# One attention layer and one recurrent layer, each with gated FFN

A Trainium2 kernel in Tile, and a series of changes to it. Each change is traced through the code, then its result is given.

The kernel keeps 256 tokens feature-major in SBUF and multiplies them by weight tiles that `chunk()` streams in the sequence listed in `order`; each weight is split into `hi` and `lo` float32r parts, so that TensorE adds up the product in PSUM in several passes. Every `step()` in a projection advances `clock` and runs at most one due closure from `waiting`, so norm, attention and recurrence work is interleaved with the projections in a fixed order. TensorE follows the order of the code, while ScalarE, VectorE and GpSimd are scheduled from tracked dependencies, and `table_op` chains the table-bound activations in code order. The recurrent layer holds a current block and a next block: the next block's convolution inputs are projected while the gates, decays and scans of the current one run at the offsets in `WHEN` or `WHEN_LAST`. Pools `ap` and `rp` hold the layer-specific tiles in turn, beside `cst`, `wp`, `xp` and `tp`, which stay open.

## The inputs

The reference program's inputs, by name, type and shape:

~~~text
x: float32 [1, 256, 2048]
norm_mix: float32 [2, 2048]
norm_ffn: float32 [2, 2048]
attn_w_qkv: float32 [1, 2048, 3072]
attn_q_gain: float32 [1, 128]
attn_k_gain: float32 [1, 128]
attn_w_o: float32 [1, 2048, 2048]
rnn_w_in: float32 [1, 2048, 4096]
rnn_conv_w: float32 [1, 4, 2048]
rnn_conv_b: float32 [1, 2048]
rnn_w_a: float32 [1, 2, 8, 256, 256]
rnn_b_a: float32 [1, 2, 2048]
rnn_w_i: float32 [1, 2, 8, 256, 256]
rnn_b_i: float32 [1, 2, 2048]
rnn_lambda: float32 [1, 2, 2048]
rnn_w_out: float32 [1, 2048, 2048]
ffn_w_gate: float32 [2, 2048, 5632]
ffn_w_up: float32 [2, 2048, 5632]
ffn_w_down: float32 [2, 5632, 2048]
~~~

## The kernel

This version passes the check below.

~~~python
from contextlib import ExitStack
from functools import partial
import numpy as np
import concourse.bacc as bacc
import concourse.bass as bass
import concourse.tile as tile
from concourse import mybir
from concourse._compat import with_exitstack
from concourse.bass_utils import run_bass_kernel_spmd
F32 = mybir.dt.float32
F32R = mybir.dt.float32r
AF = mybir.ActivationFunctionType
ALU = mybir.AluOpType
AX = mybir.AxisListType
P = 128
S = 256
D = 2048
KT = D // P
NQ = 16
NKV = 4
GROUP = NQ // NKV
NBLK = 8
DFF = 5632
PARTS = [16, 14, 14]
HALF = 8
COMMON = {"ss", "sq", "nv", "nr", "rsq_t", "fg", "fu"}
EPS = 1e-6
LRU_C = 8.0
GRID_W = 64
GELU_C = 0.7978845608028654
WHEN = (8, 12, 18, 22, 26, 30, 34, 38, 44, 47, 50, 53, 66, 68, 70)
WHEN_LAST = (7, 10, 14, 17, 19, 20, 21, 22, 24, 25, 26, 27, 33, 34, 35)
PK = {}
_o = 0
for _n, _w in (
    ("norm_mix", 32), ("norm_ffn", 32), ("conv_w", 64), ("conv_b", 16),
    ("b_a", 32), ("b_i", 32), ("lam", 32), ("gains", 4),
):
    PK[_n] = _o
    _o += _w
PKW = _o
@with_exitstack
def trunk(ctx, tc, w, out):
    nc = tc.nc
    act, dve, pool, pe, sync = nc.scalar, nc.vector, nc.gpsimd, nc.tensor, nc.sync
    cst = ctx.enter_context(tc.tile_pool(name="cst", bufs=1))
    wp = ctx.enter_context(tc.tile_pool(name="wp", bufs=3))
    xp = ctx.enter_context(tc.tile_pool(name="xp", bufs=16))
    tp = ctx.enter_context(tc.tile_pool(name="tp", bufs=2))
    scope = [tp]
    ps_a = ctx.enter_context(tc.tile_pool(name="ps_a", bufs=4, space=bass.MemoryType.PSUM))
    ps_m = ctx.enter_context(tc.tile_pool(name="ps_m", bufs=4, space=bass.MemoryType.PSUM))
    uid = [0]
    def nm(s):
        uid[0] += 1
        return f"{s}_{uid[0]}"
    def tmp(tag, shape=(P, S), dt=F32, bufs=2):
        pl = tp if tag in COMMON else scope[-1]
        return pl.tile(list(shape), dt, tag=tag, name=nm(tag), bufs=bufs)
    def load_w(src, kt, pieces=1):
        parts = []
        for a in range(0, kt, HALF):
            n = min(HALF, kt - a)
            raw = wp.tile([P, HALF, P], F32, tag="raw", name=nm("raw"), bufs=6)
            hi = wp.tile([P, HALF, P], F32R, tag="hi", name=nm("hi"), bufs=5)
            lo = wp.tile([P, HALF, P], F32R, tag="lo", name=nm("lo"), bufs=5)
            for i in range(0, n, n // pieces):
                sl = slice(i, i + n // pieces)
                if pieces > 1:
                    k = (a + i) // 4
                    sync.dma_start(out=xq[k], in_=w["x"][:, 4 * k : 4 * k + 4, :])
                sync.dma_start(out=raw[:, sl, :], in_=src[:, a + i : a + sl.stop, :])
                act.copy(hi[:, sl, :], raw[:, sl, :])
                dve.tensor_tensor(lo[:, sl, :], raw[:, sl, :], hi[:, sl, :].bitcast(F32), ALU.subtract)
            parts += [(hi[:, i, :], lo[:, i, :]) for i in range(n)]
        return parts
    order = [(w["w_qkv"][h % 24], KT) for h in range(NQ, NQ + 24)]
    order += [(w["w_o"][j], KT) for j in range(KT)]
    def ffn_order(l):
        at = np.cumsum([0] + PARTS)
        units = [[(w[f"w_{m}{l}"][i], KT) for m in ("gate", "up")] for i in range(at[-1])]
        seq = units[: at[1]]
        for p, n in enumerate(PARTS):
            more = units[at[p + 1] : at[p + 2]] if p + 1 < len(PARTS) else []
            seq += more[:1] + [[(w[f"w_down{l}_{p}"][j], n) for j in range(KT)]] + more[1:]
        return sum(seq, [])
    order += ffn_order(0)
    for b in range(-1, NBLK):
        xin = range(2 * b + 2, 2 * b + 4) if b + 1 < NBLK else []
        yin = range(KT + 2 * b, KT + 2 * b + 2) if b >= 0 else []
        order += [(w["w_in"][c], KT) for c in (*xin, *yin)]
    order += [(w["w_out"][j], KT) for j in range(KT)]
    order += ffn_order(1)
    loaded = []
    taken = [0]
    def chunk(ahead=1):
        n = taken[0]
        taken[0] += 1
        while len(loaded) < min(n + 1 + ahead, len(order)):
            loaded.append(load_w(*order[len(loaded)], pieces=1 if loaded else 2))
        got, loaded[n] = loaded[n], None
        return got
    clock = [0]
    waiting = []
    def later(delay, fn):
        waiting.append((clock[0] + delay, fn))
    def step():
        clock[0] += 1
        due = [i for i, (t, _) in enumerate(waiting) if t <= clock[0]]
        if due:
            waiting.pop(due[0])[1]()
    def flush():
        while waiting:
            waiting.pop(0)[1]()
    def new_acc():
        return ps_a.tile([P, 2 * S], F32, tag="acc", name=nm("acc"))
    def blocks(acc, wt, xs, k0, k1):
        for k in range(k0, k1):
            hi, lo = wt[k]
            pe.matmul(acc, hi, xs[k], start=(k == 0), stop=False)
            pe.matmul(acc[:, S:], lo, xs[k][:, :S], start=False, stop=(k == len(wt) - 1))
            step()
    def project(wt, xs):
        acc = new_acc()
        blocks(acc, wt, xs, 0, len(wt))
        return acc
    def project_sum(wt, xs):
        acc = new_acc()[:, :S]
        for k, (hi, lo) in enumerate(wt):
            pe.matmul(acc, hi, xs[k][:, :S], start=(k == 0), stop=False)
            pe.matmul(acc, hi, xs[k][:, S:], start=False, stop=False)
            pe.matmul(acc, lo, xs[k][:, :S], start=False, stop=(k == len(wt) - 1))
            step()
        return acc
    def evac(acc, tag):
        t = tmp(tag)
        act.copy(t, acc[:, S:])
        dve.tensor_tensor(t, acc[:, :S], t, ALU.add)
        return t
    def split(dst, src):
        dve.tensor_copy(dst[:, :S], src)
        dve.tensor_tensor(dst[:, S:], src, dst[:, :S].bitcast(F32), ALU.subtract)
    xq = [cst.tile([P, 4, S], F32, tag=f"x{k}", name=f"x{k}") for k in range(KT // 4)]
    x_sb = [xq[k // 4][:, k % 4, :] for k in range(KT)]
    pk = cst.tile([P, PKW], F32, tag="pk", name="pk")
    at = ctx.enter_context(ExitStack())
    ap = at.enter_context(tc.tile_pool(name="ap", bufs=2))
    scope.append(ap)
    cn = ap.tile([P, 2 * S + 2 * P], F32, tag="cn", name="cn", bufs=1)
    ones = cst.tile([P, P], F32, tag="ones", name="ones")
    eps_t = cst.tile([P, 1], F32, tag="eps", name="eps_t")
    act.dma_start(out=pk, in_=w["pk"])
    pool.memset(ones, 1.0)
    pool.memset(eps_t, EPS)
    rope_c, rope_s = cn[:, :S], cn[:, S : 2 * S]
    ident, perm = cn[:, 2 * S : 2 * S + P], cn[:, 2 * S + P :]
    def col(name, i):
        o = PK[name] + i
        return pk[:, o : o + 1]
    class Norm:
        def __init__(self, gname, gofs):
            self.g = (gname, gofs)
            self.xs = []
            self.ss = tmp("ss", bufs=1)
        def add(self, k):
            self.scale(k)
            self.square(k, pool)
        def scale(self, k):
            g = col(self.g[0], self.g[1] + k)
            t = xp.tile([P, 2 * S], F32R, tag="xg", name=nm("xg"), bufs=16)
            act.activation(t[:, :S], x_sb[k], AF.Copy, scale=g)
            dve.scalar_tensor_tensor(t[:, S:], x_sb[k], g, t[:, :S].bitcast(F32), ALU.mult, ALU.subtract)
            self.xs.append(t)
        def square(self, k, eng):
            sq = self.ss if k == 0 else tmp("sq", bufs=4)
            if eng is act:
                act.activation(sq, x_sb[k], AF.Square)
            else:
                eng.tensor_tensor(sq, x_sb[k], x_sb[k], ALU.mult)
            if k:
                pool.tensor_tensor(self.ss, self.ss, sq, ALU.add)
        def finish_later(self):
            later(10, self.finish)
        def finish(self):
            pst = ps_m.tile([P, 2 * S], F32, tag="pm", name=nm("pm"))
            pe.matmul(pst[:, :S], ones, self.ss, start=True, stop=True)
            self.v = tmp("nv", bufs=1)
            dve.tensor_scalar(self.v, pst[:, :S], 1.0 / D, EPS, ALU.mult, ALU.add)
            self.r = rsqrt(self.v, "nr")
    def rsqrt(v, tag):
        r = tmp(tag)
        t = tmp("rsq_t")
        table_act(t, v, AF.Ln)
        table_act(r, t, AF.Exp, scale=-0.5)
        dve.tensor_tensor(t, v, r, ALU.mult)
        dve.scalar_tensor_tensor(t, t, -0.5, r, ALU.mult, ALU.mult)
        dve.scalar_tensor_tensor(r, t, 1.5, r, ALU.add, ALU.mult)
        return r
    def add_residual(j, acc, norm):
        dve.tensor_tensor(x_sb[j], x_sb[j], acc[:, :S], ALU.add)
        dve.tensor_tensor(x_sb[j], x_sb[j], acc[:, S:], ALU.add)
        if norm is not None:
            norm.add(j)
    prev = [None]
    def table_op(i):
        if prev[0] is not None:
            tc.add_manual_dep(
                i.ins, prev[0].ins.name,
                mybir.DependencyInfo(mybir.DependencyClass.NoSync, mybir.DependencyReason.DATA),
                reason="activation tables",
            )
        prev[0] = i
    def table_act(*a, **k):
        table_op(act.activation(*a, **k))
    def ln_exp_tables():
        table_op(act.preload_act_table_set("natural_log_exp_and_others"))
    ln_exp_tables()
    n0 = Norm("norm_mix", 0)
    first = chunk(0)
    for k in range(KT):
        n0.scale(k)
    for k in range(KT):
        n0.square(k, act if k % 2 else pool)
    act.dma_start(out=cn, in_=w["cn"])
    eb = ap.tile([P, S], F32, tag="eb", name="eb", bufs=1)
    def first_rms():
        n0.finish()
        dve.tensor_scalar(eb, n0.v, EPS, None, ALU.mult)
    acc0 = project(first, n0.xs)
    later(20, first_rms)
    rope = []
    for i, sc in ((0, float(P) ** -0.5), (2, 1.0)):
        c = ap.tile([P, S], F32, tag=f"rc{i}", name=f"rc{i}", bufs=1)
        s = ap.tile([P, S], F32, tag=f"rs{i}", name=f"rs{i}", bufs=1)
        dve.tensor_scalar(c, rope_c, col("gains", i), sc, ALU.mult, ALU.mult)
        dve.tensor_scalar(s, rope_s, col("gains", i + 1), sc, ALU.mult, ALU.mult)
        rope.append((c, s))
    def head_norm_rope(acc, tabs, dst, then=None, delay=6):
        c, s = tabs
        y = evac(acc, "hy")
        sq = tmp("hsq")
        act.activation(sq, y, AF.Square)
        a = tmp("ha")
        pool.tensor_tensor(a, y, c, ALU.mult)
        def stage():
            pst = ps_m.tile([P, 2 * S], F32, tag="pm", name=nm("pm"))
            pe.matmul(pst[:, :S], ones, sq, start=True, stop=True)
            pe.matmul(pst[:, S:], perm, y, start=True, stop=True)
            v = tmp("hv")
            dve.scalar_tensor_tensor(v, pst[:, :S], 1.0 / P, eb, ALU.mult, ALU.add)
            f = rsqrt(v, "hf")
            b = tmp("hb")
            dve.tensor_tensor(b, pst[:, S:], s, ALU.mult)
            pool.tensor_tensor(a, a, b, ALU.add)
            dve.tensor_tensor(dst, a, f, ALU.mult)
            if then:
                later(14, then)
        later(delay, stage)
    kT = [ap.tile([P, S], F32, tag=f"kT{h}", name=f"kT{h}", bufs=1) for h in range(NKV)]
    vt = [ap.tile([P, 2, P], F32, tag=f"vt{h}", name=f"vt{h}", bufs=1) for h in range(NKV)]
    for h in range(NKV):
        acc = project(chunk(), n0.xs) if h else acc0
        head_norm_rope(acc, rope[1], kT[h], delay=10 if h else 24)
    lam = pk[:, PK["lam"] : PK["lam"] + 32]
    cs = cst.tile([P, 32], F32, tag="cs", name="cs")
    ncs = cst.tile([P, 32], F32, tag="ncs", name="ncs")
    e, s, s2, q = (tmp(f"lr{i}", (P, 32), bufs=1) for i in range(4))
    dve.tensor_scalar(s, lam, -1.0, None, ALU.mult)
    dve.tensor_tensor(e, lam, s, ALU.max)
    table_act(e, e, AF.Exp, scale=-1.0)
    dve.tensor_scalar(s2, e, 2.0, None, ALU.add)
    dve.reciprocal(s2, s2)
    dve.tensor_tensor(e, e, s2, ALU.mult)
    dve.tensor_tensor(s2, e, e, ALU.mult)
    dve.tensor_scalar(q, s2, 2.0 / 15.0, 2.0 / 13.0, ALU.mult, ALU.add)
    for d in (11, 9, 7, 5, 3, 1):
        dve.tensor_tensor(q, q, s2, ALU.mult)
        dve.tensor_scalar(q, q, 2.0 / d, None, ALU.add)
    dve.tensor_tensor(q, q, e, ALU.mult)
    dve.scalar_tensor_tensor(q, s, 0.0, q, ALU.max, ALU.add)
    dve.tensor_scalar(cs, q, LRU_C, None, ALU.mult)
    dve.tensor_scalar(ncs, q, -LRU_C, None, ALU.mult)
    def value(h, acc):
        t = evac(acc, "hy")
        dve.tensor_tensor(t, t, n0.r, ALU.mult)
        def stage():
            pst = ps_m.tile([P, 2 * S], F32, tag="pm", name=nm("pm"))
            for a in range(2):
                pe.transpose(pst[:, a * P : (a + 1) * P], t[:, a * P : (a + 1) * P], ident)
            act.copy(vt[h][:].rearrange("p a d -> p (a d)"), pst[:, :S])
        later(9, stage)
    for h in range(NKV):
        value(h, project(chunk(), n0.xs))
    def attend(h, acc, dst):
        q = tmp("hq")
        g = h // GROUP
        def scores():
            sc = ps_m.tile([P, 2, S], F32, tag="pm", name=nm("pm"))
            for a in range(2):
                pe.matmul(sc[:, a, :], q[:, a * P : (a + 1) * P], kT[g], start=True, stop=True)
            mx = tmp("mx", (P, 2))
            dve.tensor_reduce(mx, sc, AX.X, ALU.max, negate=True)
            pr = tmp("pr", (P, 2, S))
            sm = tmp("sm", (P, 2))
            for a in range(2):
                table_act(pr[:, a, :], sc[:, a, :], AF.Exp, bias=mx[:, a : a + 1], accum_out=sm[:, a : a + 1])
            rs = tmp("rs", (P, 2))
            dve.reciprocal(rs, sm)
            for a in range(2):
                dve.tensor_scalar(pr[:, a, :], pr[:, a, :], rs[:, a : a + 1], None, ALU.mult)
            def turn():
                pt = ps_m.tile([P, 2, S], F32, tag="pm", name=nm("pm"))
                for b in range(2):
                    for a in range(2):
                        pe.transpose(pt[:, b, a * P : (a + 1) * P], pr[:, a, b * P : (b + 1) * P], ident)
                pT = tmp("pT", (P, 2, S))
                act.copy(pT, pt)
                def values():
                    po = ps_m.tile([P, 2 * S], F32, tag="pm", name=nm("pm"))
                    for b in range(2):
                        pe.matmul(po[:, :S], vt[g][:, b, :], pT[:, b, :], start=(b == 0), stop=(b == 1))
                    split(dst, po[:, :S])
                later(6, values)
            later(11, turn)
        head_norm_rope(acc, rope[0], q, scores)
    def act_tile():
        return xp.tile([P, 2 * S], F32R, tag="act", name=nm("act"), bufs=18)
    o_t = [act_tile() for _ in range(NQ)]
    for h in range(NQ):
        attend(h, project(chunk(h < NQ - 1), n0.xs), o_t[h])
    nf = Norm("norm_ffn", 0)
    head = [(new_acc(), chunk(1 - j)) for j in range(2)]
    for acc, wt in head:
        blocks(acc, wt, o_t, 0, 12)
    flush()
    at.close()
    scope.pop()
    for j in range(KT):
        if j < 2:
            acc, wt = head[j]
            blocks(acc, wt, o_t, 12, KT)
        else:
            acc = project(chunk(), o_t)
        add_residual(j, acc, nf)
    nf.finish_later()
    def ffn(l, norm, nxt):
        def unit(i, last=False):
            g = evac(project(chunk(), norm.xs), "fg")
            dve.tensor_tensor(g, g, norm.r, ALU.mult)
            table_act(g, g, AF.Silu)
            pool.tensor_tensor(g, g, norm.r, ALU.mult)
            if last:
                u = tmp("fu")
                dve.tensor_tensor(u, project_sum(chunk(), norm.xs), g, ALU.mult)
            else:
                u = evac(project(chunk(), norm.xs), "fu")
                dve.tensor_tensor(u, u, g, ALU.mult)
            h = act_tile()
            split(h, u)
            return h
        bounds = np.cumsum([0] + PARTS)
        hid = [unit(i) for i in range(PARTS[0])]
        for p, n in enumerate(PARTS):
            last = p == len(PARTS) - 1
            cur = hid
            hid = [] if last else [unit(bounds[p + 1])]
            for j in range(KT):
                if last and j == KT - 1:
                    dve.tensor_tensor(x_sb[j], x_sb[j], project_sum(chunk(), cur), ALU.add)
                    if nxt is not None:
                        nxt.add(j)
                else:
                    add_residual(j, project(chunk(), cur), nxt if last else None)
                if last and nxt is None:
                    sync.dma_start(out=out[:, j, :], in_=x_sb[j])
            if not last:
                hid += [unit(i, i == DFF // P - 1) for i in range(bounds[p + 1] + 1, bounds[p + 2])]
        if nxt is not None:
            nxt.finish_later()
    nr = Norm("norm_mix", KT)
    ffn(0, nf, nr)
    rt = ctx.enter_context(ExitStack())
    scope.append(rt.enter_context(tc.tile_pool(name="rp", bufs=2)))
    def conv_branch(ct):
        acc = project_sum(chunk(), nr.xs)
        b = tmp("cb", (P, S + 4))
        pool.memset(b[:, 0:2], 0.0)
        pool.memset(b[:, S + 2 : S + 4], 0.0)
        dve.tensor_tensor(b[:, 2 : S + 2], acc, nr.r, ALU.mult)
        xc = tmp("xc", bufs=4)
        act.activation(xc, b[:, 0:S], AF.Identity, bias=col("conv_b", ct), scale=col("conv_w", ct))
        for k in range(1, 4):
            dve.scalar_tensor_tensor(xc, b[:, k : k + S], col("conv_w", KT * k + ct), xc, ALU.mult, ALU.add)
        xs = tmp("xs", (P, 2 * S), F32R, bufs=4)
        split(xs, xc)
        return xc, xs
    def gelu_branch(ct, eng):
        acc = project_sum(chunk(), nr.xs)
        y = tmp("fg")
        dve.tensor_tensor(y, acc, nr.r, ALU.mult)
        t = tmp("fu")
        eng.tensor_tensor(t, y, y, ALU.mult)
        eng.tensor_scalar(t, t, 0.044715, 1.0, ALU.mult, ALU.add)
        eng.tensor_tensor(t, t, y, ALU.mult)
        return y, t
    def load_gates(b, g):
        raw = tmp("graw", (P, 4, P), bufs=2)
        hi = tmp("ghi", (P, 4, P), F32R, bufs=2)
        lo = tmp("glo", (P, 4, P), F32R, bufs=2)
        sync.dma_start(out=raw, in_=w["w_gates"][b, :, 4 * g : 4 * g + 4, :])
        act.copy(hi, raw)
        pool.tensor_tensor(lo, raw, hi[:].bitcast(F32), ALU.subtract)
        return hi, lo
    class Block:
        def __init__(self, b):
            self.b = b
            self.eng = pool if b < NBLK - 1 else dve
            self.gw = {}
            self.xcs, self.ys, self.gls = [], [], []
            self.gate, self.th, self.hs = {}, {}, {}
        def load(self, i):
            self.gw[i] = load_gates(self.b, i)
        def gelu(self):
            for y, t in self.ys:
                table_act(t, t, AF.Tanh, scale=GELU_C)
                gl = tmp("gl")
                self.eng.tensor_scalar(t, t, 0.5, 0.5, ALU.mult, ALU.add)
                self.eng.tensor_tensor(gl, y, t, ALU.mult)
                self.gls.append(gl)
        def gates(self, g):
            b = self.b
            hi, lo = self.gw[g]
            pst = ps_m.tile([P, 2 * S], F32, tag="pm", name=nm("pm"))
            for j in range(2):
                o = pst[:, j * S : (j + 1) * S]
                for k in range(2):
                    m = 2 * k + j
                    x = self.xcs[k][1]
                    pe.matmul(o, hi[:, m, :], x[:, :S], start=(k == 0), stop=False)
                    pe.matmul(o, hi[:, m, :], x[:, S:], start=False, stop=False)
                    pe.matmul(o, lo[:, m, :], x[:, :S], start=False, stop=(k == 1))
            if g < 2:
                self.load(g + 2)
            for j in range(2):
                bias = col("b_a" if g < 2 else "b_i", (g % 2) * KT + 2 * b + j)
                sg = tmp(f"sg{g}")
                table_act(sg, pst[:, j * S : (j + 1) * S], AF.Sigmoid, bias=bias)
                if g >= 2:
                    pool.tensor_tensor(sg, sg, self.xcs[j][0], ALU.mult)
                else:
                    self.th[g, j] = tmp("th", bufs=4)
                    c = g * KT + 2 * b + j
                    table_act(self.th[g, j], sg, AF.Tanh, scale=cs[:, c : c + 1])
                self.gate[g, j] = sg
        def decay(self, d, j):
            a, th, c = self.gate[d, j], self.th[d, j], d * KT + 2 * self.b + j
            table_act(a, a, AF.Exp, scale=ncs[:, c : c + 1])
            q = tmp("sq", bufs=4)
            self.eng.tensor_tensor(q, a, a, ALU.mult)
            dve.scalar_tensor_tensor(th, q, 1.0, th, ALU.add, ALU.mult)
        def scan(self, d, j):
            a, th = self.gate[d, j], self.th[d, j]
            table_act(th, th, AF.Sqrt)
            dve.tensor_tensor(th, th, self.gate[2 + d, j], ALU.mult)
            h = tmp("h", bufs=4)
            if d == 0:
                dve.tensor_tensor_scan(h, a, th, 0.0, ALU.mult, ALU.add)
            else:
                dve.tensor_tensor_scan(h[:, ::-1], a[:, ::-1], th[:, ::-1], 0.0, ALU.mult, ALU.add)
                self.eng.tensor_tensor(self.hs[j], self.hs[j], h, ALU.add)
            self.hs.setdefault(j, h)
        def finish(self, j):
            h = self.hs[j]
            self.eng.tensor_tensor(h, h, self.gls[j], ALU.mult)
            split(g_t[2 * self.b + j], h)
    g_t = [act_tile() for _ in range(KT)]
    units = [(d, j) for j in range(2) for d in range(2)]
    blk = nxt = None
    for b in range(-1, NBLK):
        blk, nxt = nxt, Block(b + 1) if b + 1 < NBLK else None
        if blk:
            work = [partial(blk.gates, g) for g in range(4)]
            work += [partial(blk.decay, *u) for u in units]
            work += [partial(blk.scan, *u) for u in units]
            work += [blk.gelu] + [partial(blk.finish, j) for j in range(2)]
            when = WHEN if nxt else WHEN_LAST
            for t, fn in zip(when, work):
                later(t, fn)
        if nxt:
            nxt.xcs = [conv_branch(2 * b + 2 + i) for i in range(2)]
            for g in range(2):
                later(WHEN[2 + g] + 1 - 2 * KT if blk else 0, partial(nxt.load, g))
        if blk:
            blk.ys = [gelu_branch(2 * b + i, blk.eng) for i in range(2)]
    nf = Norm("norm_ffn", KT)
    head = [(new_acc(), chunk(1 - j)) for j in range(2)]
    for acc, wt in head:
        blocks(acc, wt, g_t, 0, KT - 2)
    flush()
    rt.close()
    scope.pop()
    for j in range(KT):
        if j < 2:
            acc, wt = head[j]
            blocks(acc, wt, g_t, KT - 2, KT)
        else:
            acc = project(chunk(), g_t)
        add_residual(j, acc, nf)
    nf.finish_later()
    ffn(1, nf, None)
def _tiles(a):
    k, n = a.shape
    return np.ascontiguousarray(a.reshape(k // P, P, n // P, P).transpose(2, 1, 0, 3))
def _feat(a):
    return a.reshape(-1, P).T
def _consts():
    f = np.float32
    nf = P // 4
    freqs = f(10000.0) ** (-np.arange(nf, dtype=f) / f(nf))
    p = np.arange(P)
    t = np.arange(S)
    axis, half, fr = p // 64, (p % 64) // 32, freqs[p % 32]
    pos = np.where(axis[:, None] == 0, (t // GRID_W)[None, :], (t % GRID_W)[None, :]).astype(f)
    ang = pos * fr[:, None]
    sgn = np.where(half == 0, f(-1.0), f(1.0))[:, None]
    eye = np.eye(P, dtype=f)
    return np.ascontiguousarray(np.concatenate([np.cos(ang), np.sin(ang) * sgn, eye, eye[p ^ 32]], 1).astype(f))
def kernel(**inp):
    inp = {k: np.asarray(v) for k, v in inp.items()}
    swap = np.arange(P) ^ 32
    gq, gk = inp["attn_q_gain"][0], inp["attn_k_gain"][0]
    pk = np.concatenate(
        [
            _feat(inp["norm_mix"]), _feat(inp["norm_ffn"]), _feat(inp["rnn_conv_w"][0]),
            _feat(inp["rnn_conv_b"][0]), _feat(inp["rnn_b_a"][0]), _feat(inp["rnn_b_i"][0]),
            _feat(inp["rnn_lambda"][0]), np.stack([gq, gq[swap], gk, gk[swap]], 1),
        ],
        1,
    )
    arr = {
        "x": np.ascontiguousarray(inp["x"][0].reshape(S, KT, P).transpose(2, 1, 0)),
        "pk": np.ascontiguousarray(pk),
        "cn": _consts(),
        "w_qkv": _tiles(inp["attn_w_qkv"][0]),
        "w_o": _tiles(inp["attn_w_o"][0]),
        "w_in": _tiles(inp["rnn_w_in"][0]),
        "w_out": _tiles(inp["rnn_w_out"][0]),
    }
    gates = np.concatenate([inp["rnn_w_a"][0], inp["rnn_w_i"][0]], 0)
    gates = gates.reshape(4, NBLK, 2, P, 2, P).transpose(1, 3, 0, 2, 4, 5)
    arr["w_gates"] = np.ascontiguousarray(gates).reshape(NBLK, P, 16, P)
    for l in range(2):
        arr[f"w_gate{l}"] = _tiles(inp["ffn_w_gate"][l])
        arr[f"w_up{l}"] = _tiles(inp["ffn_w_up"][l])
        r0 = 0
        for p, n in enumerate(PARTS):
            arr[f"w_down{l}_{p}"] = _tiles(inp["ffn_w_down"][l][r0 * P : (r0 + n) * P])
            r0 += n
    nc = bacc.Bacc("TRN2", target_bir_lowering=False, num_devices=1)
    w = {n: nc.dram_tensor(f"in_{n}_dram", a.shape, F32, kind="ExternalInput").ap() for n, a in arr.items()}
    out = nc.dram_tensor("out_0_dram", (P, KT, S), F32, kind="ExternalOutput").ap()
    with tile.TileContext(nc, schedule_with_timeline_sim=True) as tc:
        with tc.manual_schedule(engines={mybir.EngineType.PE}):
            trunk(tc, w, out)
    r = run_bass_kernel_spmd(nc, [{f"in_{n}_dram": a for n, a in arr.items()}], core_ids=[0])
    got = np.asarray(r.results[0]["out_0_dram"])
    return np.ascontiguousarray(got.transpose(2, 1, 0)).reshape(1, S, D)
~~~

## The check

Each version is built for the chip and then run in the instruction-level simulator with its race detector on. The run must end, and the outputs must be finite and agree with the reference within bounds. A version can fail by a data race (a PSUM bank conflict among them), a semaphore race, a deadlock, NaN or inf, wrong values, a read of memory that it has not written, or a refusal by the build. The simulator fills memory that was never written with NaN and refuses most reads of bytes that still belong to an earlier tile. Tile gives a tile its slot at its first write; tiles of one tag take their slots in the order in which the code first writes them, while other ready work may be reordered; a deadlock over slots is found when the kernel is built.

## Change 1, to the kernel above

~~~diff
--- before.py
+++ after.py
@@ -28,8 +28,8 @@
 LRU_C = 8.0
 GRID_W = 64
 GELU_C = 0.7978845608028654
-WHEN = (8, 12, 18, 22, 26, 30, 34, 38, 44, 47, 50, 53, 66, 68, 70)
-WHEN_LAST = (7, 10, 14, 17, 19, 20, 21, 22, 24, 25, 26, 27, 33, 34, 35)
+WHEN = (20, 24, 33, 37, 42, 46, 50, 54, 66, 67, 69, 71, 73)
+WHEN_LAST = (11, 14, 20, 23, 27, 28, 29, 30, 33, 34, 35, 36, 37)
 PK = {}
 _o = 0
 for _n, _w in (
@@ -85,10 +85,8 @@
             seq += more[:1] + [[(w[f"w_down{l}_{p}"][j], n) for j in range(KT)]] + more[1:]
         return sum(seq, [])
     order += ffn_order(0)
-    for b in range(-1, NBLK):
-        xin = range(2 * b + 2, 2 * b + 4) if b + 1 < NBLK else []
-        yin = range(KT + 2 * b, KT + 2 * b + 2) if b >= 0 else []
-        order += [(w["w_in"][c], KT) for c in (*xin, *yin)]
+    for b in range(NBLK):
+        order += [(w["w_in"][k + 2 * b + i], KT) for k in (0, KT) for i in range(2)]
     order += [(w["w_out"][j], KT) for j in range(KT)]
     order += ffn_order(1)
     loaded = []
@@ -180,7 +178,7 @@
             if k:
                 pool.tensor_tensor(self.ss, self.ss, sq, ALU.add)
         def finish_later(self):
-            later(10, self.finish)
+            later(5, self.finish)
         def finish(self):
             pst = ps_m.tile([P, 2 * S], F32, tag="pm", name=nm("pm"))
             pe.matmul(pst[:, :S], ones, self.ss, start=True, stop=True)
@@ -455,35 +453,35 @@
         def decay(self, d, j):
             a, th, c = self.gate[d, j], self.th[d, j], d * KT + 2 * self.b + j
             table_act(a, a, AF.Exp, scale=ncs[:, c : c + 1])
-            q = tmp("sq", bufs=4)
+            q = tmp("aq")
             self.eng.tensor_tensor(q, a, a, ALU.mult)
             dve.scalar_tensor_tensor(th, q, 1.0, th, ALU.add, ALU.mult)
         def scan(self, d, j):
             a, th = self.gate[d, j], self.th[d, j]
             table_act(th, th, AF.Sqrt)
             dve.tensor_tensor(th, th, self.gate[2 + d, j], ALU.mult)
-            h = tmp("h", bufs=4)
+            h = tmp("h")
             if d == 0:
                 dve.tensor_tensor_scan(h, a, th, 0.0, ALU.mult, ALU.add)
             else:
                 dve.tensor_tensor_scan(h[:, ::-1], a[:, ::-1], th[:, ::-1], 0.0, ALU.mult, ALU.add)
-                self.eng.tensor_tensor(self.hs[j], self.hs[j], h, ALU.add)
-            self.hs.setdefault(j, h)
-        def finish(self, j):
-            h = self.hs[j]
-            self.eng.tensor_tensor(h, h, self.gls[j], ALU.mult)
-            split(g_t[2 * self.b + j], h)
+            self.hs[d] = h
+            if d == 1:
+                h = self.hs[0]
+                self.eng.tensor_tensor(h, h, self.hs[1], ALU.add)
+                self.eng.tensor_tensor(h, h, self.gls[j], ALU.mult)
+                split(g_t[2 * self.b + j], h)
     g_t = [act_tile() for _ in range(KT)]
     units = [(d, j) for j in range(2) for d in range(2)]
     blk = nxt = None
     for b in range(-1, NBLK):
         blk, nxt = nxt, Block(b + 1) if b + 1 < NBLK else None
         if blk:
+            when = WHEN if nxt else WHEN_LAST
             work = [partial(blk.gates, g) for g in range(4)]
             work += [partial(blk.decay, *u) for u in units]
+            work += [blk.gelu]
             work += [partial(blk.scan, *u) for u in units]
-            work += [blk.gelu] + [partial(blk.finish, j) for j in range(2)]
-            when = WHEN if nxt else WHEN_LAST
             for t, fn in zip(when, work):
                 later(t, fn)
         if nxt:
~~~

The change reorders the `w_in` entries of `order` block by block, shortens the `finish_later` delay, moves `gelu` ahead of the scans under new `WHEN` tables, and folds `finish` into `scan` with two `h` slots. Two things are to be checked: whether the `w_in` entries stand in the order in which `conv_branch` and `gelu_branch` call `chunk()`, and whether `self.gls[j]` exists when `scan(1, j)` reads it.

The new `order` lists columns 2b, 2b+1, 16+2b, 17+2b of `w_in` for each `b`, so this part begins 0, 1, 16, 17, 2, 3, 18, 19. `chunk()` hands entries out by the counter `taken[0]` alone. The loop, which still starts at `b = -1`, calls `conv_branch` for 0 and 1, then `conv_branch` for 2 and 3, then `gelu_branch` for 0 and 1. The third and fourth calls want columns 2 and 3 and receive 16 and 17; the fifth and sixth want 16 and 17 and receive 2 and 3. The swap repeats through `b = 6`, and only the first two and last two of the 32 calls match.

`blk.ys` is set after 64 steps, `gelu` is due at 66, and `scan(1, 0)` and `scan(1, 1)` at 69 and 73. In the last block these are 32, 33, 35 and 37, so `self.gls[j]` exists each time.

All `w_in` entries have 16 tiles of one shape, so nothing in the build objects. Twenty-eight projections use the wrong weights, and the output is finite but wrong.

Verdict: it gives wrong values.

Result: the version gave wrong values.

~~~text
output 0 (1, 256, 2048): relative error 1.160e+00 (under 2e-2 is asked for); farthest at (0, 31, 106): 21.770668029785156 for -44.016807556152344
~~~

## Change 2, to the kernel above

~~~diff
--- before.py
+++ after.py
@@ -28,8 +28,9 @@
 LRU_C = 8.0
 GRID_W = 64
 GELU_C = 0.7978845608028654
-WHEN = (8, 12, 18, 22, 26, 30, 34, 38, 44, 47, 50, 53, 66, 68, 70)
-WHEN_LAST = (7, 10, 14, 17, 19, 20, 21, 22, 24, 25, 26, 27, 33, 34, 35)
+GB = 2
+WHEN = (20, 23, 24, 36, 39, 42, 46, 50, 54, 66, 67, 69, 71, 73)
+WHEN_LAST = (11, 13, 14, 22, 24, 27, 28, 29, 30, 33, 34, 35, 36, 37)
 PK = {}
 _o = 0
 for _n, _w in (
@@ -394,27 +395,26 @@
         xs = tmp("xs", (P, 2 * S), F32R, bufs=4)
         split(xs, xc)
         return xc, xs
-    def gelu_branch(ct, eng):
+    def gelu_branch(ct):
         acc = project_sum(chunk(), nr.xs)
         y = tmp("fg")
         dve.tensor_tensor(y, acc, nr.r, ALU.mult)
         t = tmp("fu")
-        eng.tensor_tensor(t, y, y, ALU.mult)
-        eng.tensor_scalar(t, t, 0.044715, 1.0, ALU.mult, ALU.add)
-        eng.tensor_tensor(t, t, y, ALU.mult)
+        pool.tensor_tensor(t, y, y, ALU.mult)
+        pool.tensor_scalar(t, t, 0.044715, 1.0, ALU.mult, ALU.add)
+        pool.tensor_tensor(t, t, y, ALU.mult)
         return y, t
-    def load_gates(b, g):
-        raw = tmp("graw", (P, 4, P), bufs=2)
-        hi = tmp("ghi", (P, 4, P), F32R, bufs=2)
-        lo = tmp("glo", (P, 4, P), F32R, bufs=2)
-        sync.dma_start(out=raw, in_=w["w_gates"][b, :, 4 * g : 4 * g + 4, :])
+    def load_gates(b, i):
+        raw = tmp("graw", (P, HALF, P), bufs=1)
+        hi = tmp("ghi", (P, HALF, P), F32R, bufs=GB)
+        lo = tmp("glo", (P, HALF, P), F32R, bufs=GB)
+        sync.dma_start(out=raw, in_=w["w_gates"][b, :, HALF * i : HALF * i + HALF, :])
         act.copy(hi, raw)
         pool.tensor_tensor(lo, raw, hi[:].bitcast(F32), ALU.subtract)
         return hi, lo
     class Block:
         def __init__(self, b):
             self.b = b
-            self.eng = pool if b < NBLK - 1 else dve
             self.gw = {}
             self.xcs, self.ys, self.gls = [], [], []
             self.gate, self.th, self.hs = {}, {}, {}
@@ -424,23 +424,21 @@
             for y, t in self.ys:
                 table_act(t, t, AF.Tanh, scale=GELU_C)
                 gl = tmp("gl")
-                self.eng.tensor_scalar(t, t, 0.5, 0.5, ALU.mult, ALU.add)
-                self.eng.tensor_tensor(gl, y, t, ALU.mult)
+                pool.tensor_scalar(t, t, 0.5, 0.5, ALU.mult, ALU.add)
+                pool.tensor_tensor(gl, y, t, ALU.mult)
                 self.gls.append(gl)
         def gates(self, g):
             b = self.b
-            hi, lo = self.gw[g]
+            hi, lo = self.gw[g // 2]
             pst = ps_m.tile([P, 2 * S], F32, tag="pm", name=nm("pm"))
             for j in range(2):
                 o = pst[:, j * S : (j + 1) * S]
                 for k in range(2):
-                    m = 2 * k + j
+                    m = 4 * (g % 2) + 2 * k + j
                     x = self.xcs[k][1]
                     pe.matmul(o, hi[:, m, :], x[:, :S], start=(k == 0), stop=False)
                     pe.matmul(o, hi[:, m, :], x[:, S:], start=False, stop=False)
                     pe.matmul(o, lo[:, m, :], x[:, :S], start=False, stop=(k == 1))
-            if g < 2:
-                self.load(g + 2)
             for j in range(2):
                 bias = col("b_a" if g < 2 else "b_i", (g % 2) * KT + 2 * b + j)
                 sg = tmp(f"sg{g}")
@@ -455,43 +453,43 @@
         def decay(self, d, j):
             a, th, c = self.gate[d, j], self.th[d, j], d * KT + 2 * self.b + j
             table_act(a, a, AF.Exp, scale=ncs[:, c : c + 1])
-            q = tmp("sq", bufs=4)
-            self.eng.tensor_tensor(q, a, a, ALU.mult)
+            q = tmp("aq")
+            pool.tensor_tensor(q, a, a, ALU.mult)
             dve.scalar_tensor_tensor(th, q, 1.0, th, ALU.add, ALU.mult)
         def scan(self, d, j):
             a, th = self.gate[d, j], self.th[d, j]
             table_act(th, th, AF.Sqrt)
             dve.tensor_tensor(th, th, self.gate[2 + d, j], ALU.mult)
-            h = tmp("h", bufs=4)
+            h = tmp("h")
             if d == 0:
                 dve.tensor_tensor_scan(h, a, th, 0.0, ALU.mult, ALU.add)
             else:
                 dve.tensor_tensor_scan(h[:, ::-1], a[:, ::-1], th[:, ::-1], 0.0, ALU.mult, ALU.add)
-                self.eng.tensor_tensor(self.hs[j], self.hs[j], h, ALU.add)
-            self.hs.setdefault(j, h)
-        def finish(self, j):
-            h = self.hs[j]
-            self.eng.tensor_tensor(h, h, self.gls[j], ALU.mult)
-            split(g_t[2 * self.b + j], h)
+            self.hs[d] = h
+            if d == 1:
+                h = self.hs[0]
+                pool.tensor_tensor(h, h, self.hs[1], ALU.add)
+                pool.tensor_tensor(h, h, self.gls[j], ALU.mult)
+                split(g_t[2 * self.b + j], h)
     g_t = [act_tile() for _ in range(KT)]
     units = [(d, j) for j in range(2) for d in range(2)]
     blk = nxt = None
     for b in range(-1, NBLK):
         blk, nxt = nxt, Block(b + 1) if b + 1 < NBLK else None
         if blk:
-            work = [partial(blk.gates, g) for g in range(4)]
+            when = WHEN if nxt else WHEN_LAST
+            work = [partial(blk.gates, 0), partial(blk.gates, 1), partial(blk.load, 1)]
+            work += [partial(blk.gates, 2), partial(blk.gates, 3)]
             work += [partial(blk.decay, *u) for u in units]
+            work += [blk.gelu]
             work += [partial(blk.scan, *u) for u in units]
-            work += [blk.gelu] + [partial(blk.finish, j) for j in range(2)]
-            when = WHEN if nxt else WHEN_LAST
             for t, fn in zip(when, work):
                 later(t, fn)
         if nxt:
             nxt.xcs = [conv_branch(2 * b + 2 + i) for i in range(2)]
-            for g in range(2):
-                later(WHEN[2 + g] + 1 - 2 * KT if blk else 0, partial(nxt.load, g))
+            later(WHEN[4] - 2 * KT if blk else 0, partial(nxt.load, 0))
         if blk:
-            blk.ys = [gelu_branch(2 * b + i, blk.eng) for i in range(2)]
+            blk.ys = [gelu_branch(2 * b + i) for i in range(2)]
     nf = Norm("norm_ffn", KT)
     head = [(new_acc(), chunk(1 - j)) for j in range(2)]
     for acc, wt in head:
~~~

The change loads gate weights in two halves of eight tiles with `GB` buffers, retimes the recurrent work, folds `finish` into `scan`, and puts the last block's `self.eng` work on `pool`. Two things are to be checked: whether `gw[g // 2]` and the new `m` select gate `g`'s weights, and whether the `rp` tiles fit in SBUF beside the pools still open.

The host layout `transpose(1, 3, 0, 2, 4, 5)` puts gate `g`, row half `k`, column half `j` at tile 4g + 2k + j of 16. `load_gates(b, i)` brings tiles 8i to 8i+7, which are gates 2i and 2i+1. `gw[g // 2]` with `m = 4 * (g % 2) + 2 * k + j` therefore addresses exactly gate `g`.

`graw` is now 4096 bytes per partition once; `ghi` and `glo` are 4096 bytes with `GB` = 2, so the three take 20480. The rest of `rp` is `cb` 2112 after padding, `xc` 4096, `xs` 8192, `gl` 2048, `sg0` to `sg3` 8192, `th` 4096, `aq` 2048 and `h` 2048. The sum is 53312 bytes.

After `at.close()` the open SBUF pools are `cst` 18176, `wp` 65536, `xp` 69632 and `tp` 14336, together 167680. The Trainium skill's page "SBUF — State Buffer" gives about 208 KiB usable per partition, 212992 bytes, which leaves at most 45312. `rp` is 8000 bytes larger than that, so its allocation is refused.

Verdict: the build refuses it.

Result: the version was refused by the build.

~~~text
ValueError: Not enough space for pool "rp" with 52.0625 kb per partition, max_allocated=0 in MemoryType.SB. There was 44.09375 kb per partition left
  Pool allocated at kernel.py:384
  line 562, in kernel: trunk(tc, w, out)
~~~

## Change 3, to the kernel above

This one passes the check and is taken as given; some later changes start from it.

~~~diff
--- before.py
+++ after.py
@@ -28,8 +28,8 @@
 LRU_C = 8.0
 GRID_W = 64
 GELU_C = 0.7978845608028654
-WHEN = (8, 12, 18, 22, 26, 30, 34, 38, 44, 47, 50, 53, 66, 68, 70)
-WHEN_LAST = (7, 10, 14, 17, 19, 20, 21, 22, 24, 25, 26, 27, 33, 34, 35)
+WHEN = (20, 23, 24, 36, 39, 42, 46, 50, 54, 66, 67, 69, 71, 73)
+WHEN_LAST = (11, 13, 14, 22, 24, 27, 28, 29, 30, 33, 34, 35, 36, 37)
 PK = {}
 _o = 0
 for _n, _w in (
@@ -216,7 +216,10 @@
         table_op(act.preload_act_table_set("natural_log_exp_and_others"))
     ln_exp_tables()
     n0 = Norm("norm_mix", 0)
-    first = chunk(0)
+    for i in range(4):
+        sync.dma_start(out=xq[i], in_=w["x"][:, 4 * i : 4 * i + 4, :])
+        if i == 0:
+            first = chunk(0)
     for k in range(KT):
         n0.scale(k)
     for k in range(KT):
@@ -227,7 +230,7 @@
         n0.finish()
         dve.tensor_scalar(eb, n0.v, EPS, None, ALU.mult)
     acc0 = project(first, n0.xs)
-    later(20, first_rms)
+    later(10, first_rms)
     rope = []
     for i, sc in ((0, float(P) ** -0.5), (2, 1.0)):
         c = ap.tile([P, S], F32, tag=f"rc{i}", name=f"rc{i}", bufs=1)
@@ -394,27 +397,26 @@
         xs = tmp("xs", (P, 2 * S), F32R, bufs=4)
         split(xs, xc)
         return xc, xs
-    def gelu_branch(ct, eng):
+    def gelu_branch(ct):
         acc = project_sum(chunk(), nr.xs)
         y = tmp("fg")
         dve.tensor_tensor(y, acc, nr.r, ALU.mult)
         t = tmp("fu")
-        eng.tensor_tensor(t, y, y, ALU.mult)
-        eng.tensor_scalar(t, t, 0.044715, 1.0, ALU.mult, ALU.add)
-        eng.tensor_tensor(t, t, y, ALU.mult)
+        pool.tensor_tensor(t, y, y, ALU.mult)
+        pool.tensor_scalar(t, t, 0.044715, 1.0, ALU.mult, ALU.add)
+        pool.tensor_tensor(t, t, y, ALU.mult)
         return y, t
-    def load_gates(b, g):
-        raw = tmp("graw", (P, 4, P), bufs=2)
-        hi = tmp("ghi", (P, 4, P), F32R, bufs=2)
-        lo = tmp("glo", (P, 4, P), F32R, bufs=2)
-        sync.dma_start(out=raw, in_=w["w_gates"][b, :, 4 * g : 4 * g + 4, :])
+    def load_gates(b, i):
+        raw = tmp("graw", (P, HALF, P), bufs=1)
+        hi = tmp("ghi", (P, HALF, P), F32R, bufs=1)
+        lo = tmp("glo", (P, HALF, P), F32R, bufs=1)
+        sync.dma_start(out=raw, in_=w["w_gates"][b, :, HALF * i : HALF * i + HALF, :])
         act.copy(hi, raw)
         pool.tensor_tensor(lo, raw, hi[:].bitcast(F32), ALU.subtract)
         return hi, lo
     class Block:
         def __init__(self, b):
             self.b = b
-            self.eng = pool if b < NBLK - 1 else dve
             self.gw = {}
             self.xcs, self.ys, self.gls = [], [], []
             self.gate, self.th, self.hs = {}, {}, {}
@@ -424,23 +426,21 @@
             for y, t in self.ys:
                 table_act(t, t, AF.Tanh, scale=GELU_C)
                 gl = tmp("gl")
-                self.eng.tensor_scalar(t, t, 0.5, 0.5, ALU.mult, ALU.add)
-                self.eng.tensor_tensor(gl, y, t, ALU.mult)
+                pool.tensor_scalar(t, t, 0.5, 0.5, ALU.mult, ALU.add)
+                pool.tensor_tensor(gl, y, t, ALU.mult)
                 self.gls.append(gl)
         def gates(self, g):
             b = self.b
-            hi, lo = self.gw[g]
+            hi, lo = self.gw[g // 2]
             pst = ps_m.tile([P, 2 * S], F32, tag="pm", name=nm("pm"))
             for j in range(2):
                 o = pst[:, j * S : (j + 1) * S]
                 for k in range(2):
-                    m = 2 * k + j
+                    m = 4 * (g % 2) + 2 * k + j
                     x = self.xcs[k][1]
                     pe.matmul(o, hi[:, m, :], x[:, :S], start=(k == 0), stop=False)
                     pe.matmul(o, hi[:, m, :], x[:, S:], start=False, stop=False)
                     pe.matmul(o, lo[:, m, :], x[:, :S], start=False, stop=(k == 1))
-            if g < 2:
-                self.load(g + 2)
             for j in range(2):
                 bias = col("b_a" if g < 2 else "b_i", (g % 2) * KT + 2 * b + j)
                 sg = tmp(f"sg{g}")
@@ -455,43 +455,43 @@
         def decay(self, d, j):
             a, th, c = self.gate[d, j], self.th[d, j], d * KT + 2 * self.b + j
             table_act(a, a, AF.Exp, scale=ncs[:, c : c + 1])
-            q = tmp("sq", bufs=4)
-            self.eng.tensor_tensor(q, a, a, ALU.mult)
+            q = tmp("aq")
+            pool.tensor_tensor(q, a, a, ALU.mult)
             dve.scalar_tensor_tensor(th, q, 1.0, th, ALU.add, ALU.mult)
         def scan(self, d, j):
             a, th = self.gate[d, j], self.th[d, j]
             table_act(th, th, AF.Sqrt)
             dve.tensor_tensor(th, th, self.gate[2 + d, j], ALU.mult)
-            h = tmp("h", bufs=4)
+            h = tmp("h")
             if d == 0:
                 dve.tensor_tensor_scan(h, a, th, 0.0, ALU.mult, ALU.add)
             else:
                 dve.tensor_tensor_scan(h[:, ::-1], a[:, ::-1], th[:, ::-1], 0.0, ALU.mult, ALU.add)
-                self.eng.tensor_tensor(self.hs[j], self.hs[j], h, ALU.add)
-            self.hs.setdefault(j, h)
-        def finish(self, j):
-            h = self.hs[j]
-            self.eng.tensor_tensor(h, h, self.gls[j], ALU.mult)
-            split(g_t[2 * self.b + j], h)
+            self.hs[d] = h
+            if d == 1:
+                h = self.hs[0]
+                pool.tensor_tensor(h, h, self.hs[1], ALU.add)
+                pool.tensor_tensor(h, h, self.gls[j], ALU.mult)
+                split(g_t[2 * self.b + j], h)
     g_t = [act_tile() for _ in range(KT)]
     units = [(d, j) for j in range(2) for d in range(2)]
     blk = nxt = None
     for b in range(-1, NBLK):
         blk, nxt = nxt, Block(b + 1) if b + 1 < NBLK else None
         if blk:
-            work = [partial(blk.gates, g) for g in range(4)]
+            when = WHEN if nxt else WHEN_LAST
+            work = [partial(blk.gates, 0), partial(blk.gates, 1), partial(blk.load, 1)]
+            work += [partial(blk.gates, 2), partial(blk.gates, 3)]
             work += [partial(blk.decay, *u) for u in units]
+            work += [blk.gelu]
             work += [partial(blk.scan, *u) for u in units]
-            work += [blk.gelu] + [partial(blk.finish, j) for j in range(2)]
-            when = WHEN if nxt else WHEN_LAST
             for t, fn in zip(when, work):
                 later(t, fn)
         if nxt:
             nxt.xcs = [conv_branch(2 * b + 2 + i) for i in range(2)]
-            for g in range(2):
-                later(WHEN[2 + g] + 1 - 2 * KT if blk else 0, partial(nxt.load, g))
+            later(WHEN[4] - 2 * KT if blk else 0, partial(nxt.load, 0))
         if blk:
-            blk.ys = [gelu_branch(2 * b + i, blk.eng) for i in range(2)]
+            blk.ys = [gelu_branch(2 * b + i) for i in range(2)]
     nf = Norm("norm_ffn", KT)
     head = [(new_acc(), chunk(1 - j)) for j in range(2)]
     for acc, wt in head:
~~~

## Change 4, on top of change 3

~~~diff
--- before.py
+++ after.py
@@ -28,8 +28,8 @@
 LRU_C = 8.0
 GRID_W = 64
 GELU_C = 0.7978845608028654
-WHEN = (20, 23, 24, 36, 39, 42, 46, 50, 54, 66, 67, 69, 71, 73)
-WHEN_LAST = (11, 13, 14, 22, 24, 27, 28, 29, 30, 33, 34, 35, 36, 37)
+WHEN = (20, 23, 24, 36, 39, 42, 46, 50, 54, 67, 68, 71, 74, 77)
+WHEN_LAST = (2, 4, 5, 14, 16, 20, 22, 24, 26, 33, 34, 36, 38, 40)
 PK = {}
 _o = 0
 for _n, _w in (
@@ -216,10 +216,7 @@
         table_op(act.preload_act_table_set("natural_log_exp_and_others"))
     ln_exp_tables()
     n0 = Norm("norm_mix", 0)
-    for i in range(4):
-        sync.dma_start(out=xq[i], in_=w["x"][:, 4 * i : 4 * i + 4, :])
-        if i == 0:
-            first = chunk(0)
+    first = chunk(0)
     for k in range(KT):
         n0.scale(k)
     for k in range(KT):
@@ -230,7 +227,7 @@
         n0.finish()
         dve.tensor_scalar(eb, n0.v, EPS, None, ALU.mult)
     acc0 = project(first, n0.xs)
-    later(10, first_rms)
+    later(20, first_rms)
     rope = []
     for i, sc in ((0, float(P) ** -0.5), (2, 1.0)):
         c = ap.tile([P, S], F32, tag=f"rc{i}", name=f"rc{i}", bufs=1)
~~~

The change drops the extra `x` DMAs, returns `first_rms` to its later slot, spreads the scans in `WHEN`, and starts the last block's gates earlier in `WHEN_LAST`. Two things are to be checked: whether `eb` is written before the first `head_norm_rope` stage reads it, and whether the last block's `gates` can take `sg0` to `sg3` slots without waiting on scans issued after them.

`first_rms` is queued with delay 20 once `acc0` is projected. The first `head_norm_rope` queues its `stage` at the same clock with delay 24, and the next comes at 16 + 10 = 26. `eb` is written ahead of both readers.

One iteration with a current and a next block has 64 steps, so block 6's `gelu` and scans at 67, 68, 71, 74, 77 fall at steps 3, 4, 7, 10, 13 of the last iteration. `WHEN_LAST` puts block 7's `gates(0)` at step 2, ahead of them all. Its first `table_act(sg, ..., AF.Sigmoid, ...)` writes a new `sg0` tile. The tag has two slots, held by block 6's `gate[0, 0]` and `gate[0, 1]`, which `scan(0, 0)` at 4 and `scan(0, 1)` at 10 read last.

`scan(0, 0)` needs `table_act(th, th, AF.Sqrt)` first, and `table_op` chains that Sqrt behind every earlier table operation, block 7's Sigmoid included. The Sigmoid waits for an `sg0` slot, the slot for the scan, the scan for the Sqrt, the Sqrt for the Sigmoid. The circle is closed. Block 6's `gelu` is chained behind the Sigmoid as well, so its two `fg` tiles stay held.

Verdict: it deadlocks.

Result: the version deadlocked.

~~~text
DeadlockException: Deadlock detected!
Tile sg0_2342_13034 (needed by I-13035, InstActivation from kernel.py::214) is waiting for a slot of tag 'sg0' of pool 'rp' (bufs=2); all of that tag's slots are held by sg0_2288_12725, sg0_2290_12729.
Tile fg_2366_13181 (needed by I-13182, InstTensorTensor from kernel.py::400) is waiting for a slot of tag 'fg' of pool 'tp' (bufs=2); all of that tag's slots are held by fg_2321_12921, fg_2332_12996.
Tile hi_2406_13409 (needed by I-13412, InstTensorCopy from kernel.py::73) is waiting for a slot of tag 'hi' of pool 'wp' (bufs=5); all of that tag's slots are held by hi_2372_13194, hi_2384_13273, hi_2387_13279, hi_2400_13397, hi_2403_13403.
[cut]
~~~

## Change 5, to the kernel above

~~~diff
--- before.py
+++ after.py
@@ -28,7 +28,7 @@
 LRU_C = 8.0
 GRID_W = 64
 GELU_C = 0.7978845608028654
-WHEN = (8, 12, 18, 22, 26, 30, 34, 38, 44, 47, 50, 53, 66, 68, 70)
+WHEN = (16, 20, 26, 30, 34, 38, 42, 46, 52, 55, 58, 61, 66, 68, 70)
 WHEN_LAST = (7, 10, 14, 17, 19, 20, 21, 22, 24, 25, 26, 27, 33, 34, 35)
 PK = {}
 _o = 0
@@ -421,6 +421,7 @@
         def load(self, i):
             self.gw[i] = load_gates(self.b, i)
         def gelu(self):
+            table_op(act.preload_act_table_set("sigmoid_and_others"))
             for y, t in self.ys:
                 table_act(t, t, AF.Tanh, scale=GELU_C)
                 gl = tmp("gl")
~~~

The change delays the entries of `WHEN` up to the scans and adds a preload of the `sigmoid_and_others` table set, chained through `table_op`, at the start of `gelu`. Two things are to be checked: whether every activation after the preload runs with a table set that contains its function, and whether each `nxt.load` under the new `WHEN` follows the `gates` matmuls that read the `ghi` and `glo` slots it reuses.

`table_op` gives the preload an edge from the last table operation before it, and the next `table_act` an edge from the preload. It therefore lies between the block's final Sqrt and the two Tanh of `gelu`. The Trainium skill's page "ScalarE: Activation LUTs" lists tanh in `sigmoid_and_others`, so those two, and the next block's Sigmoid and Tanh, find their function. Exp, Sqrt, Silu and Ln come later; the page states that a back-end pass puts a load before every activation that needs one. The unchained Copy and Identity activations are in every set. The preload writes no tile, so it takes no slot.

`gates(2)` and `gates(3)` are due at 26 and 30. The two `nxt.load` entries are appended at step 32 with delays 26 + 1 - 32 = -5 and 30 + 1 - 32 = -1, so both are due at once. The first pops at 33; at 34 a `decay` ahead of it in the list pops, and the second load follows at 35. Each reuses a `ghi` and `glo` slot whose reading matmuls were issued at 26 or 30.

Verdict: it passes the check.

Result: the version passed the check.

## Change 6, on top of change 3

~~~diff
--- before.py
+++ after.py
@@ -216,10 +216,7 @@
         table_op(act.preload_act_table_set("natural_log_exp_and_others"))
     ln_exp_tables()
     n0 = Norm("norm_mix", 0)
-    for i in range(4):
-        sync.dma_start(out=xq[i], in_=w["x"][:, 4 * i : 4 * i + 4, :])
-        if i == 0:
-            first = chunk(0)
+    first = chunk(0)
     for k in range(KT):
         n0.scale(k)
     for k in range(KT):
@@ -230,7 +227,7 @@
         n0.finish()
         dve.tensor_scalar(eb, n0.v, EPS, None, ALU.mult)
     acc0 = project(first, n0.xs)
-    later(10, first_rms)
+    later(20, first_rms)
     rope = []
     for i, sc in ((0, float(P) ** -0.5), (2, 1.0)):
         c = ap.tile([P, S], F32, tag=f"rc{i}", name=f"rc{i}", bufs=1)
@@ -424,9 +421,8 @@
             self.gw[i] = load_gates(self.b, i)
         def gelu(self):
             for y, t in self.ys:
-                table_act(t, t, AF.Tanh, scale=GELU_C)
+                table_act(t, t, AF.Sigmoid, scale=2.0 * GELU_C)
                 gl = tmp("gl")
-                pool.tensor_scalar(t, t, 0.5, 0.5, ALU.mult, ALU.add)
                 pool.tensor_tensor(gl, y, t, ALU.mult)
                 self.gls.append(gl)
         def gates(self, g):
@@ -475,23 +471,20 @@
                 split(g_t[2 * self.b + j], h)
     g_t = [act_tile() for _ in range(KT)]
     units = [(d, j) for j in range(2) for d in range(2)]
-    blk = nxt = None
-    for b in range(-1, NBLK):
-        blk, nxt = nxt, Block(b + 1) if b + 1 < NBLK else None
-        if blk:
-            when = WHEN if nxt else WHEN_LAST
-            work = [partial(blk.gates, 0), partial(blk.gates, 1), partial(blk.load, 1)]
-            work += [partial(blk.gates, 2), partial(blk.gates, 3)]
-            work += [partial(blk.decay, *u) for u in units]
-            work += [blk.gelu]
-            work += [partial(blk.scan, *u) for u in units]
-            for t, fn in zip(when, work):
-                later(t, fn)
-        if nxt:
-            nxt.xcs = [conv_branch(2 * b + 2 + i) for i in range(2)]
-            later(WHEN[4] - 2 * KT if blk else 0, partial(nxt.load, 0))
-        if blk:
-            blk.ys = [gelu_branch(2 * b + i) for i in range(2)]
+    for b in range(NBLK):
+        blk = Block(b)
+        blk.xcs = [conv_branch(2 * b + i) for i in range(2)]
+        blk.load(0)
+        blk.ys = [gelu_branch(2 * b + i) for i in range(2)]
+        tight = b == NBLK - 1
+        at_ = (1, 2, 4, 14, 15, 16, 16, 16, 16, 18, 19, 20, 21) if tight else (1, 2, 5, 17, 20, 22, 24, 26, 28, 33, 38, 43, 48)
+        work = [blk.gelu]
+        work += [partial(blk.gates, g) for g in range(4)]
+        work += [partial(blk.decay, *u) for u in units]
+        work += [partial(blk.scan, *u) for u in units]
+        for t, fn in zip(at_, work):
+            later(t, fn)
+        later(at_[2], partial(blk.load, 1))
     nf = Norm("norm_ffn", KT)
     head = [(new_acc(), chunk(1 - j)) for j in range(2)]
     for acc, wt in head:
~~~

The change restores the original `x` loading and `first_rms` delay, computes the gelu through `Sigmoid`, and replaces the two-block pipeline by a loop that projects each block's `conv_branch` and `gelu_branch` together. Two things are to be checked: whether `load(1)` refills the single `ghi` and `glo` only after `gates(1)` has read them, and whether `order` lists the `w_in` tiles in the sequence in which this loop calls `chunk()`.

In `at_` for the ordinary blocks, `gates(1)` is due at 5, and `load(1)` is appended afterwards with `at_[2]`, also 5. One entry pops per step in list order, so `gates(1)` runs at 5 and `load(1)` at 6; in the last block they run at 4 and 5. `gates(3)` comes at 20, and the next block's `load(0)` is called at 32, counted from the same clock. Each refill follows its readers, and the single slots hold.

`order` still comes from the loop starting at `b = -1`, so its `w_in` part reads 0, 1, 2, 3, 16, 17, 4, 5, 18, 19. The new loop calls `conv_branch` for 0 and 1, then at once `gelu_branch` for 0 and 1, then `conv_branch` for 2 and 3. `chunk()` returns entries by position only. The third and fourth calls want columns 16 and 17 and receive 2 and 3; the fifth and sixth want 2 and 3 and receive 16 and 17.

The swap goes on to the end, where columns 30 and 31 match again, so 28 of the 32 projections use the wrong weights. All tiles share one shape, and the output is finite but wrong.

Verdict: it gives wrong values.

Result: the version gave wrong values.

~~~text
output 0 (1, 256, 2048): relative error 1.160e+00 (under 2e-2 is asked for); farthest at (0, 31, 106): 21.770666122436523 for -44.016807556152344
~~~

## Change 7, to the kernel above

~~~diff
--- before.py
+++ after.py
@@ -28,8 +28,8 @@
 LRU_C = 8.0
 GRID_W = 64
 GELU_C = 0.7978845608028654
-WHEN = (8, 12, 18, 22, 26, 30, 34, 38, 44, 47, 50, 53, 66, 68, 70)
-WHEN_LAST = (7, 10, 14, 17, 19, 20, 21, 22, 24, 25, 26, 27, 33, 34, 35)
+WHEN = (20, 24, 33, 37, 42, 46, 50, 54, 66, 67, 69, 71, 73)
+WHEN_LAST = (11, 14, 20, 23, 27, 28, 29, 30, 33, 34, 35, 36, 37)
 PK = {}
 _o = 0
 for _n, _w in (
@@ -374,13 +374,32 @@
                 if last and nxt is None:
                     sync.dma_start(out=out[:, j, :], in_=x_sb[j])
             if not last:
-                hid += [unit(i, i == DFF // P - 1) for i in range(bounds[p + 1] + 1, bounds[p + 2])]
+                hid += [unit(i) for i in range(bounds[p + 1] + 1, bounds[p + 2])]
         if nxt is not None:
             nxt.finish_later()
     nr = Norm("norm_mix", KT)
     ffn(0, nf, nr)
     rt = ctx.enter_context(ExitStack())
     scope.append(rt.enter_context(tc.tile_pool(name="rp", bufs=2)))
+    lam = pk[:, PK["lam"] : PK["lam"] + 32]
+    cs = cst.tile([P, 32], F32, tag="cs", name="cs")
+    ncs = cst.tile([P, 32], F32, tag="ncs", name="ncs")
+    e, s, s2, q = (tmp(f"lr{i}", (P, 32), bufs=1) for i in range(4))
+    dve.tensor_scalar(s, lam, -1.0, None, ALU.mult)
+    dve.tensor_tensor(e, lam, s, ALU.max)
+    table_act(e, e, AF.Exp, scale=-1.0)
+    dve.tensor_scalar(s2, e, 2.0, None, ALU.add)
+    dve.reciprocal(s2, s2)
+    dve.tensor_tensor(e, e, s2, ALU.mult)
+    dve.tensor_tensor(s2, e, e, ALU.mult)
+    dve.tensor_scalar(q, s2, 2.0 / 15.0, 2.0 / 13.0, ALU.mult, ALU.add)
+    for d in (11, 9, 7, 5, 3, 1):
+        dve.tensor_tensor(q, q, s2, ALU.mult)
+        dve.tensor_scalar(q, q, 2.0 / d, None, ALU.add)
+    dve.tensor_tensor(q, q, e, ALU.mult)
+    dve.scalar_tensor_tensor(q, s, 0.0, q, ALU.max, ALU.add)
+    dve.tensor_scalar(cs, q, LRU_C, None, ALU.mult)
+    dve.tensor_scalar(ncs, q, -LRU_C, None, ALU.mult)
     def conv_branch(ct):
         acc = project_sum(chunk(), nr.xs)
         b = tmp("cb", (P, S + 4))
@@ -455,35 +474,35 @@
         def decay(self, d, j):
             a, th, c = self.gate[d, j], self.th[d, j], d * KT + 2 * self.b + j
             table_act(a, a, AF.Exp, scale=ncs[:, c : c + 1])
-            q = tmp("sq", bufs=4)
+            q = tmp("aq")
             self.eng.tensor_tensor(q, a, a, ALU.mult)
             dve.scalar_tensor_tensor(th, q, 1.0, th, ALU.add, ALU.mult)
         def scan(self, d, j):
             a, th = self.gate[d, j], self.th[d, j]
             table_act(th, th, AF.Sqrt)
             dve.tensor_tensor(th, th, self.gate[2 + d, j], ALU.mult)
-            h = tmp("h", bufs=4)
+            h = tmp("h")
             if d == 0:
                 dve.tensor_tensor_scan(h, a, th, 0.0, ALU.mult, ALU.add)
             else:
                 dve.tensor_tensor_scan(h[:, ::-1], a[:, ::-1], th[:, ::-1], 0.0, ALU.mult, ALU.add)
-                self.eng.tensor_tensor(self.hs[j], self.hs[j], h, ALU.add)
-            self.hs.setdefault(j, h)
-        def finish(self, j):
-            h = self.hs[j]
-            self.eng.tensor_tensor(h, h, self.gls[j], ALU.mult)
-            split(g_t[2 * self.b + j], h)
+            self.hs[d] = h
+            if d == 1:
+                h = self.hs[0]
+                self.eng.tensor_tensor(h, h, self.hs[1], ALU.add)
+                self.eng.tensor_tensor(h, h, self.gls[j], ALU.mult)
+                split(g_t[2 * self.b + j], h)
     g_t = [act_tile() for _ in range(KT)]
     units = [(d, j) for j in range(2) for d in range(2)]
     blk = nxt = None
     for b in range(-1, NBLK):
         blk, nxt = nxt, Block(b + 1) if b + 1 < NBLK else None
         if blk:
+            when = WHEN if nxt else WHEN_LAST
             work = [partial(blk.gates, g) for g in range(4)]
             work += [partial(blk.decay, *u) for u in units]
+            work += [blk.gelu]
             work += [partial(blk.scan, *u) for u in units]
-            work += [blk.gelu] + [partial(blk.finish, j) for j in range(2)]
-            when = WHEN if nxt else WHEN_LAST
             for t, fn in zip(when, work):
                 later(t, fn)
         if nxt:
~~~

The change repeats the `lam` computation under the `rp` pool, uses the split projection for the last FFN unit, retimes the recurrent work, and folds `finish` into `scan`. Two things are to be checked: whether the second `cs` and `ncs` tiles can take the single slots of the first and are the ones `Block` reads, and whether `rp`, with `lr0` to `lr3` and `aq`, fits in the remaining SBUF.

The first `cs` and `ncs` are each written by one `dve.tensor_scalar`, and no code reads them before the names are bound again. Their last access is that write, so the single `cst` slots are free for the second pair. `Block` looks up `cs` and `ncs` when its methods run, after the second binding. This place holds.

`lr0` to `lr3` are not in `COMMON`, so `tmp` puts the second set in `rp`, 4 × 128 = 512 bytes per partition. `aq` adds two slots, 2048 bytes, and `h` with two slots takes 2048. The others are `cb` 2112 after padding, `xc` 4096, `xs` 8192, `graw`, `ghi` and `glo` 12288, `gl` 2048, `sg0` to `sg3` 8192 and `th` 4096. The sum is 45632 bytes.

Pools `cst` 18176, `wp` 65536, `xp` 69632 and `tp` 14336 are open, together 167680. The Trainium skill's page "SBUF — State Buffer" puts usable space at about 208 KiB, 212992 bytes, leaving at most 45312. `rp` is 320 bytes beyond that, so the build cannot place it.

Verdict: the build refuses it.

Result: the version was refused by the build.

~~~text
ValueError: Not enough space for pool "rp" with 44.5625 kb per partition, max_allocated=0 in MemoryType.SB. There was 44.09375 kb per partition left
  Pool allocated at kernel.py:383
  line 583, in kernel: trunk(tc, w, out)
~~~
